# A change to a kernel

A Trainium2 kernel in raw Bass. Each change is traced through the code before it is run; then its result is given, and at the end why.

## The inputs

From the reference program:

~~~python
D_MODEL = 2048
BATCH = 1
SEQ = 256
DEPTH = 1
HG_HEADS = 16
HG_KDIM = 128
HG_VDIM = D_MODEL // HG_HEADS
HG_FDIM = HG_HEADS * HG_KDIM
HG_VWIDTH = HG_HEADS * HG_VDIM
HG_CHUNK = 64
MLA_HEADS = 16
Q_LORA = 512
KV_LORA = 512
QK_NOPE = 128
QK_ROPE = 64
V_DIM = 128
QK_DIM = QK_NOPE + QK_ROPE
ROPE_THETA = 10000.0
ATTN_BLOCK = 128
FF_MULT = 256
D_FF = ((8 * D_MODEL + 3 * FF_MULT - 1) // (3 * FF_MULT)) * FF_MULT
N_MOD = 6
EPS = 1e-6
IN_SIZES = (HG_FDIM, HG_FDIM, HG_VWIDTH, HG_VWIDTH,
            Q_LORA, KV_LORA, QK_ROPE,
            D_MODEL, D_MODEL)
IN_WIDTH = sum(IN_SIZES)
kernel_name = "hybrid_hgrn2_mla_swiglu_sandwich_adaln"
_drawn_inputs = setup_inputs
def setup_inputs(seed: int = 0) -> dict:
    key = jax.random.key(seed)
    ks = jax.random.split(key, 24)
    f32 = jnp.float32
    def nrm(k, shape, scale):
        return jax.random.normal(k, shape, f32) * scale
    def gain(k, shape):
        return 1.0 + 0.02 * jax.random.normal(k, shape, f32)
    L = DEPTH
    x = jax.random.normal(ks[0], (BATCH, SEQ, D_MODEL), f32)
    c = jax.random.normal(ks[1], (BATCH, D_MODEL), f32)
    offset = jax.random.randint(ks[2], (BATCH, 1), 0, 4096, dtype=jnp.int32)
    positions = (jnp.arange(SEQ, dtype=jnp.int32)[None, :] + offset).astype(jnp.int32)
    return {
        "x": x,
        "c": c,
        "positions": positions,
        "w_ada": nrm(ks[3], (L, D_MODEL, N_MOD * D_MODEL), 0.5 * D_MODEL ** -0.5),
        "b_ada": nrm(ks[4], (L, N_MOD * D_MODEL), 0.01),
        "g_pre_mix": gain(ks[5], (L, D_MODEL)),
        "w_in": nrm(ks[6], (L, D_MODEL, IN_WIDTH), D_MODEL ** -0.5),
        "lb_logits": nrm(ks[7], (DEPTH + 1, HG_FDIM), 0.1),
        "g_hg_out": gain(ks[8], (L, HG_VDIM)),
        "w_o_hg": nrm(ks[9], (L, HG_VWIDTH, D_MODEL), HG_VWIDTH ** -0.5),
        "g_q_lora": gain(ks[10], (L, Q_LORA)),
        "w_uq": nrm(ks[11], (L, Q_LORA, MLA_HEADS * QK_DIM), Q_LORA ** -0.5),
        "g_kv_lora": gain(ks[12], (L, KV_LORA)),
        "w_ukv": nrm(ks[13], (L, KV_LORA, MLA_HEADS * (QK_NOPE + V_DIM)), KV_LORA ** -0.5),
        "w_o_mla": nrm(ks[14], (L, MLA_HEADS * V_DIM, D_MODEL), (MLA_HEADS * V_DIM) ** -0.5),
        "w_out": nrm(ks[15], (L, D_MODEL, D_MODEL), D_MODEL ** -0.5),
        "g_post_mix": gain(ks[16], (L, D_MODEL)),
        "g_pre_ffn": gain(ks[17], (L, D_MODEL)),
        "w_gate_up": nrm(ks[18], (L, D_MODEL, 2 * D_FF), D_MODEL ** -0.5),
        "w_down": nrm(ks[19], (L, D_FF, D_MODEL), D_FF ** -0.5),
        "g_post_ffn": gain(ks[20], (L, D_MODEL)),
    }
def setup_inputs(seed=0):
    import zlib
    import numpy as np
    out = dict(_drawn_inputs(seed))
    spreads = {}
    factors = {'b_ada': 3.388,
     'g_pre_mix': 7.182,
     'lb_logits': 8.0,
     'g_hg_out': 8.0,
     'g_q_lora': 8.0,
     'g_kv_lora': 8.0,
     'g_post_mix': 8.0,
     'g_pre_ffn': 21.473,
     'g_post_ffn': 34.071}
    for name, (base, spread) in spreads.items():
        noise = np.random.default_rng([zlib.crc32(name.encode()), seed]).standard_normal(out[name].shape)
        drawn = base * np.exp(spread * noise) if base else spread * noise
        out[name] = __import__('jax').numpy.asarray(drawn.astype(out[name].dtype))
    for name, factor in factors.items():
        out[name] = (out[name] * factor).astype(out[name].dtype)
    return out
~~~

## The kernel

This version passes the check below. Parts that the changes do not touch are left out, as marked.

~~~python
from contextlib import ExitStack
import concourse.bass as bass
from concourse import mybir
F32 = mybir.dt.float32
F32R = mybir.dt.float32r
I32 = mybir.dt.int32
U8 = mybir.dt.uint8
ACT = mybir.ActivationFunctionType
ALU = mybir.AluOpType
AX = mybir.AxisListType
P = 128
TT = 2
T = TT * P
D = 2048
KD = D // P
NW = 512
KC = 2
GD = D // NW
CD = KD // KC
HPG = NW // P
# ... lines 21 to 25 left out
CR = NW // P // KC
# ... lines 27 to 31 left out
RING = 4
AHEAD = RING - 1
# ... lines 34 to 56 left out
class Place:
    def __init__(self, chunk, group, chunks=0, groups=0, i=0):
        self.chunk, self.group, self.chunks, self.groups, self.i = chunk, group, chunks, groups, i
    def slot(self, c):
        return (self.chunk + c) % RING
    def turn(self, c):
        return (self.chunk + c) // RING + self.i * (self.chunks // RING)
    def through(self, c):
        return self.i * self.chunks + (self.chunk + c + 1)
    def pair(self, g):
        return (self.group + g) % 2
    def starts(self, c):
        return self.chunks == 0 and self.chunk + c < RING
    def fresh(self, g):
        return self.groups == 0 and self.group + g < 2
    def freed(self, g):
        return self.i * (self.groups // 2) + (self.group + g) // 2
def build(nc, x, vectors, consts, masks, positions, ada0, ada1, ada2, ga_bias, post_rows, w_start, w_kr, w_uqn, w_uqr, w_uk, w_uv, w_hf,
          w_hq, w_hi, w_hg, w_omla, w_ohg, w_out, w_gate, w_up, w_down, out):
    ctx = ExitStack()
    with ctx:
        def sb(name, shape, dt=F32):
            return ctx.enter_context(nc.sbuf_tensor(name, shape, dt))
        raw = sb("raw", [P, RING, KC * NW])
        whi = sb("whi", [P, RING, KC * NW], F32R)
        wlo = sb("wlo", [P, RING, KC * NW], F32R)
        ada_raw = sb("ada_raw", [P, 2, KC * NW])
        ada_acc = sb("ada_acc", [P, ADA_W])
        hT_hi = sb("hT_hi", [P, KD, T], F32R)
        hT_lo = sb("hT_lo", [P, KD, T], F32R)
# ... lines 87 to 94 left out
        yb, ya = gate[:, 0], gate[:, 1]
        x2 = att[:]
        stage = sb("stage", [P, TT, NW])
        side = sb("side", [P, TT, NW])
# ... lines 99 to 101 left out
        dec = sb("dec", [P, 2, 2 * HPG * P])
# ... lines 103 to 119 left out
        stat = sb("stat", [P, 40])
        sums = sb("sums", [P, TT, GD])
        ident = con[:, K_ID:K_ID + P]
        ones = con[:, K_ONE:K_ONE + P]
        PS = ctx.enter_context(nc.psum_tensor("PS", [P, 8, NW], F32))
        XA, XB = 4, 6
# ... lines 126 to 129 left out
        post_gain = [mixed[:, i] for i in range(2)]
# ... lines 131 to 137 left out
        all_dec = dec[:].rearrange("p a b -> p (a b)")
# ... lines 139 to 159 left out
        def pairs(t, kp):
            return t[:, 2 * kp:2 * kp + 2, :].rearrange("p k t -> p (k t)")
# ... lines 162 to 168 left out
        def sig(name):
            if name not in sems:
                sems[name] = ctx.enter_context(nc.semaphore(name))
            return sems[name]
        raw_loaded = [sig(f"raw_loaded{s}") for s in range(RING)]
        ada_loaded = [sig(f"ada_loaded{s}") for s in range(ADA_SLOTS)]
        pair_free = [sig("pair_free0"), sig("pair_free1")]
        hi_ready, lo_ready, multiplied = sig("hi_ready"), sig("lo_ready"), sig("multiplied")
# ... lines 177 to 183 left out
        def freed_by(p, groups):
            return (groups - p + 1) // 2
# ... lines 186 to 196 left out
        N_ST = GD * CD
        B_OH, G_OH = B_OM + N_ST, G_OM + GD
        B_OUT, G_OUT = B_OH + N_ST, G_OH + GD
        B_FF, G_FF = B_OUT + N_ST, G_OUT + GD
# ... lines 201 to 213 left out
        E_UP, E_DOWN, E_LAST = CD, 2 * CD, F_N
# ... lines 215 to 228 left out
        KP = KD // 2
        HALF = KP // 2
        def row_bank(u):
            return (XB, XB + 1, 2 * place_tail.pair(I_HI), 2 * place_tail.pair(I_HI) + 1)[u] if u < HALF else XA + u % 2 if u < KP else XA + u % 4
        def row_home(u):
            stage_i, kp = divmod(u, KP)
            if stage_i == 0:
                return (rT_hi, rT_lo, kp) if kp < HALF else (hT_hi, hT_lo, kp)
            if stage_i == 1:
                return (hT_hi, hT_lo, kp) if kp < HALF else (rT_hi, rT_lo, kp - HALF)
            return (hT_hi, hT_lo, (kp + HALF) % KP)
        def row_freed(u):
            stage_i, kp = divmod(u, KP)
            if stage_i == 0:
                return place_lead.through(T_HF - 1) + (NG - 1) * T_N if kp < HALF else place_tail.through(T_UQ - 1)
# ... lines 244 to 249 stand in the diff
            sp.dma_start(vec[:], vectors).then_inc(sig("vectors_loaded"), 16)
            sp.dma_start(pos[:], positions).then_inc(sig("positions_loaded"), 16)
            sp.dma_start(con[:], consts).then_inc(sig("constants_loaded"), 16)
            def load_ada0(a):
                if a >= ADA_SLOTS:
                    sp.wait_ge(ada_step, a - ADA_SLOTS + 1)
                sp.dma_start(ada0_slot[a % ADA_SLOTS], ada0[a]).then_inc(ada_loaded[a % ADA_SLOTS], 16)
            sp.dma_start(yb, x).then_inc(sig("x_loaded"), 16)
            for a in range(KD):
                load_ada0(a)
            def load(pl, c, src, width=NW):
                if not pl.starts(c):
                    sp.wait_ge(lo_ready, pl.through(c) - RING)
                sp.dma_start(raw[:, pl.slot(c), 0:KC * width], src).then_inc(raw_loaded[pl.slot(c)], 16)
# ... lines 264 to 303 left out
            for pl, w, steps, first in ((place_om, w_omla, ADA_OM, S_OM), (place_oh, w_ohg, ADA_OH, S_OH)):
                for c in range(N_ST):
# ... lines 306 to 308 left out
                    if pl is place_oh and c == CD:
                        sp.wait_ge(sig("rows_transposed"), KP)
                        sp.dma_start(x2, x).then_inc(sig("x_again"), 16)
            for c in range(N_ST):
                load(place_out, c, w_out[c // CD, c % CD])
                if c == CD:
                    sp.wait_ge(sig("rows_transposed"), 3 * KP)
                    sp.dma_start(last_sum, ga_bias).then_inc(sig("bias_loaded"), 16)
                    sp.dma_start(post_gain[1], post_rows).then_inc(sig("rows_loaded"), 16)
            first = Place(B_FF, G_FF)
# ... lines 319 to 346 left out
            for tt in range(TT):
                for h in range(2):
                    sp.wait_ge(sig("x_final"), tt * GD + 2 * h + 2)
                    cols = slice(h * 2 * NW, (h + 1) * 2 * NW)
                    sp.dma_start(out[:, tt, cols], x2[:, tt, cols]).then_inc(sig("stored"), 16)
            sp.wait_ge(sig("stored"), 16 * TT * 2)
        @block.scalar
        def _(act):
            def high(pl, c, width=NW):
                act.wait_ge(raw_loaded[pl.slot(c)], (pl.turn(c) + 1) * 16)
                if not pl.starts(c):
                    act.wait_ge(multiplied, pl.through(c) - RING)
                w = KC * width
                nc.scalar.activation(whi[:, pl.slot(c), 0:w], raw[:, pl.slot(c), 0:w], ACT.Copy)\
                  .then_inc(hi_ready, 1)
            def from_pair(pl, g, c, dst, func=ACT.Copy, free=True, done=None):
                act.wait_ge(multiplied, pl.through(c))
                p = pl.pair(g)
                i = nc.scalar.activation(dst, banks(2 * p), func)
                i.then_inc(pair_free[p] if free else sig(done), 1)
            def square_sum(src, junk, to):
                return nc.scalar.activation(junk, src, ACT.Square, accum_out=to)
# ... lines 369 to 376 left out
            for tt in range(TT):
                if tt:
                    act.wait_ge(sig("x_squared"), tt)
                square_sum(yb[:, tt], gate[:, 1, tt], stat[:, tt:tt + 1]).then_inc(sig("x_squared"), 1)
# ... lines 381 to 384 left out
            for kp in range(KD // 2):
                act.wait_ge(sig("x_transposed"), kp + 1)
                nc.scalar.activation(xT[:, kp], PS[:, kp % 4, :], ACT.Copy).then_inc(sig("xT_copied"), 1)
            pl = place_c()
            def scale_quarter(n):
                act.wait_ge(sig("scale_h_ready"), n + 1)
                for kp in range(n * KP_Q, (n + 1) * KP_Q):
# ... lines 392 to 397 left out
                    nc.scalar.activation(pairs(hT_hi, kp), xT[:, kp], ACT.Copy).then_inc(sig("h_high"), 1)
            def summed(j):
                g = (PH - 1) * SG + j
                act.wait_ge(pair_free[pl.pair(g)], pl.freed(g) + 1)
# ... lines 402 to 440 left out
            nc.scalar.activation(krT[:].rearrange("p v t -> p (v t)"), PS[:, XA, :], ACT.Copy).then_inc(sig("krT_copied"), 1)
            gate_sigmoid(2 * GD - 1)
            def rows_high(u):
                hi, _, kp = row_home(u)
                act.wait_ge(sig("rows_transposed"), u + 1)
                act.wait_ge(multiplied, row_freed(u))
                gain = vec[:, C_GHG:C_GHG + 1] if u // KP == 1 else 1.0
                nc.scalar.activation(pairs(hi, kp), PS[:, row_bank(u), :], ACT.Copy, scale=gain).then_inc(sig("rows_high"), 1)
            def recur(pl, t, g):
# ... lines 450 to 455 left out
                if t == 4:
                    act.wait_ge(sig("hq_transposed"), g + 1)
                    nc.scalar.activation(qT[:], by_tile(XA), ACT.Sigmoid).then_inc(sig("q_sigmoid"), 1)
# ... lines 459 to 470 left out
                if t == DECAY[-1] + 1:
                    act.wait_ge(sig("cross_scored"), g + 1)
                    nc.scalar.activation(pTx, by_tile(XB)[:, HPG:], ACT.Copy).then_inc(sig("cross_copied"), 1)
                if t == T_UQ + 2:
                    from_pair(pl, I_HG, T_UQ - 1, side[:], ACT.Sigmoid, False, "og_sigmoid")
                if t == T_OSQ:
                    act.wait_ge(sig("o_summed"), g + 1)
                    nc.scalar.activation(dec[:, 0, :], flat_banks(XB), ACT.Square).then_inc(sig("o_squared"), 1)
            def attention(pl, t, g, back):
# ... lines 480 to 483 left out
                if t == 24:
                    act.wait_ge(sig("q_transposed"), g + 1)
                    nc.scalar.activation(qT[:], by_tile(XA), ACT.Copy).then_inc(sig("qT_copied"), 1)
# ... lines 487 to 489 left out
                if t == 27:
                    act.wait_ge(sig("k_transposed"), g + 1)
                    nc.scalar.activation(kT[:], by_tile(XB), ACT.Copy).then_inc(sig("kT_copied"), 1)
# ... lines 493 to 496 left out
                if t == 30:
                    act.wait_ge(sig("scored"), g + 1)
                    nc.scalar.activation(prob[:, :, 1, :], by_tile(XB)[:, 0:HPG], ACT.Copy).then_inc(sig("scores_copied"), 1)
                if t == 32:
                    act.wait_ge(sig("max_ready"), g + 1)
                    for h in range(HPG):
                        for tt in range(TT):
                            cols = prob[:, h, tt:1 + 2 * tt, :]
                            at = tt * HPG + h
                            nc.scalar.activation(cols, cols, ACT.Exp, bias=stat[:, 16 + at:17 + at], scale=SCALE,
                                                 accum_out=stat[:, 24 + at:25 + at]).then_inc(sig("exps"), 1)
                if t == 35:
                    act.wait_ge(sig("p_transposed"), g + 1)
                    nc.scalar.activation(pT[:], by_tile(XA), ACT.Copy).then_inc(sig("p_copied"), 1)
                    nc.scalar.activation(pTx, by_tile(XB)[:, 0:HPG], ACT.Copy).then_inc(sig("p_copied"), 1)
# ... lines 512 to 545 left out
            for c in range(N_ST):
                high(place_oh, c)
                for u in {15: (16, 17), 23: (18, 19), 31: (20, 21)}.get(c, ()):
                    rows_high(u)
            pl = place_out
            def copy_gain(which):
                act.wait_ge(sig("gain_spread"), which + 1)
                for i in range(2):
                    nc.scalar.activation(post_gain[which][:, i * 2 * NW:(i + 1) * 2 * NW], flat_banks(XA + 2 * i), ACT.Copy)\
                      .then_inc(sig("gain_copied"), 1)
            def square_out(j):
                act.wait_ge(multiplied, pl.through((j + 1) * CD - 1))
                for tt in range(TT):
                    if j or tt:
                        act.wait_ge(sig("y_squared"), j * TT + tt)
# ... lines 561 to 567 stand in the diff
                    rows_high(22)
                    rows_high(23)
                if i == 2 and j:
# ... lines 571 to 597 stand in the diff
            for c in range(CD, CD + 3):
                high(first, c)
            from_pair(first, 0, CD - 1, stage[:], ACT.Sigmoid, False, "ff_sigmoid")
            for c in range(CD + 3, 2 * CD):
                high(first, c)
            with act.Fori(1, NF - 1) as n:
                pl = place_ff(n)
                for c in range(7):
                    high(pl, c)
                hidden_high(n)
                for c in range(7, CD + 3):
                    high(pl, c)
                from_pair(pl, 0, CD - 1, stage[:], ACT.Sigmoid, False, "ff_sigmoid")
                for c in range(CD + 3, F_N):
                    high(pl, c)
            pl = place_end
            for c in range(E_LAST + GD * CR):
                high(pl, c)
# ... lines 616 to 624 left out
            for n in range(2):
                p = pl.pair(2 + GD + n)
                act.wait_ge(pair_free[p], pl.freed(2 + GD + n) + 1)
# ... lines 628 to 635 left out
        def _(pool):
            def power(src, width, name, count=0):
                pool.wait_ge(sig(name + "_mean"), count + 1)
                nc.gpsimd.tensor_tensor(src, src, con[:, K_POW:K_POW + width], ALU.pow)\
                  .then_inc(sig(name + "_rsqrt"), 1)
            pool.wait_ge(sig("constants_loaded"), 16)
            power(stat[:, 0:TT], TT, "trunk")
            for j in range(2):
                power(stat[:, 4 + 2 * j:6 + 2 * j], TT, "c", j)
            pool.wait_ge(sig("kr_multiplied"), 1)
            with pool.Fori(0, NG) as g:
                for L in range(len(LEVELS) + 1):
                    if L == 0:
                        pool.wait_ge(sig("b_ready"), g * 8 + 8)
                    if L >= 2:
# ... lines 651 to 663 stand in the diff
                p = pl.pair(g)
                for c in range(a, b):
                    if c == 0 and not pl.fresh(g):
                        pe.wait_ge(pair_free[p], pl.freed(g))
                    pe.wait_ge(lo_ready, pl.through(c0 + c))
                    s = pl.slot(c0 + c)
                    for tt in range(TT):
                        for k in range(KC):
                            kt = kt0 + c * KC + k
                            tok = slice(tt * P, (tt + 1) * P)
                            cols = slice(k * width, (k + 1) * width)
                            o = PS[:, 2 * p + tt, 0:width]
                            start, stop = c == 0 and k == 0, c == n - 1 and k == KC - 1
                            nc.tensor.matmul(o, hi[:, kt, tok], whi[:, s, cols], start=start, stop=False)
                            nc.tensor.matmul(o, hi[:, kt, tok], wlo[:, s, cols], start=False, stop=False)
                            last = nc.tensor.matmul(o, lo[:, kt, tok], whi[:, s, cols], start=False, stop=stop)
                    last.then_inc(multiplied, 1)
# ... lines 681 to 693 left out
            def attend():
                for h in range(HPG):
                    cols = slice(h * P, (h + 1) * P)
# ... lines 697 to 714 left out
            def sum_quarter(q):
                pe.wait_ge(ada_step, KD * (q + 1))
                sum_rows(quarter_sum[q % 2], XA, q * (ADA_W // P)).then_inc(sig("ada0_summed"), 1)
            def kr_multiply():
                pe.wait_ge(sig("kr_loaded"), 16)
                for tt in range(TT):
                    for k in range(KD):
                        o = PS[:, XB + tt, 0:ROPE]
                        at = (k % 2) * T + tt * P
# ... lines 724 to 728 left out
            for n in range(PH):
                for j in range(SG):
# ... lines 731 to 736 left out
                    if n == PH - 1:
                        if j == 3:
                            kr_multiply()
                        if j == 4:
                            pe.wait_ge(sig("c_normed"), TT)
                            transpose_group(stage, XA).then_inc(sig("c_transposed"), 1)
                        if j == 6:
                            pe.wait_ge(sig("kr_rotated"), 1)
                            pe.wait_ge(sig("c_normed"), 2 * TT)
                            transpose_group(side, XB).then_inc(sig("c_transposed"), 1)
# ... lines 747 to 777 left out
            def recur(pl, t, g):
                if t == 1:
                    pe.wait_ge(pair_free[pl.pair(-1)], pl.freed(-1) + 1)
                    pe.wait_ge(sig("mods_read"), g + 1)
                    transpose_group(side, XA).then_inc(sig("hq_transposed"), 1)
# ... lines 783 to 816 left out
            def attention(pl, t, g, back, total):
                if t == 21:
                    pe.wait_ge(sig("krT_copied"), 1)
                    pe.wait_ge(pair_free[pl.pair(I_UQ)], pl.freed(I_UQ) + 1)
                    transpose_group(stage, XA).then_inc(sig("q_transposed"), 1)
                if t == 24:
                    if back is not None:
                        pe.wait_ge(sig("o_normed"), back + 1)
                    pe.wait_ge(pair_free[pl.pair(I_UK)], pl.freed(I_UK) + 1)
# ... lines 826 to 862 left out
                if t == 38:
                    pe.wait_ge(sig("att_scaled"), g + 1)
                    pe.wait_ge(pair_free[pl.pair(I_HF)], pl.freed(I_HF) + 1)
# ... lines 866 to 875 left out
            for t in range(T_UQ):
# ... lines 877 to 881 left out
                if t == 11:
                    pe.wait_ge(pair_free[place_tail.pair(I_HI)], place_tail.freed(I_HI) + 1)
# ... lines 884 to 892 left out
            def stage_step(stage_i, pl, c):
                j, kp = divmod(c, CD)
                hi, lo, home = row_home(stage_i * KP + kp)
                if j == 0:
                    pe.wait_ge(sig("rows_low"), stage_i * KP + kp + 1)
# ... lines 898 to 910 left out
            for c in range(N_ST):
# ... lines 912 to 915 left out
                    transpose_rows(u)
                if c == 23:
                    pe.wait_ge(ada_step, ADA0 + 2 * S_OH + 2 * ADA_N)
                    for r, acc in enumerate(ada_sum):
                        last = sum_rows(acc, XA + 1, r * HPG)
                    last.then_inc(sig("ada_summed"), 1)
            def spread_gain(which):
                pe.wait_ge(sig("gain_diagonal"), which * KD)
                for k in range(KD):
                    last = nc.tensor.matmul(PS[:, XA + k // 4, (k % 4) * P:][:, 0:P], ones,
                                            diagonal(k),
# ... lines 927 to 945 stand in the diff
                        last = nc.tensor.matmul(PS[:, XA + kp % 4, (j * TT + tt) * P:][:, 0:P],
# ... lines 947 to 959 stand in the diff
                transpose_group(stage, XA).then_inc(sig("ff_transposed"), 1)
            def channel(n, with_gain):
                pl = place_ff(n)
                if with_gain:
                    pe.wait_ge(ada_step, ADA0 + 2 * S_FF + 4 * FF_ADA)
                    pe.wait_ge(sig("ff_low"), FF_ADA)
                    for j in range(GD):
                        last = nc.tensor.matmul(PS[:, XA + j, :], ones, last_sum[:, j * NW:(j + 1) * NW], start=True, stop=True)
                    last.then_inc(sig("gain_spread"), 1)
                multiply(pl, 0, CD, 0, 0, 4, hT_hi, hT_lo)
                if with_gain:
                    pe.wait_ge(sig("gain_rows"), 2)
                hidden_transposed(pl)
                multiply(pl, 0, CD, 0, 4, CD, hT_hi, hT_lo)
# ... lines 974 to 986 left out
            for j in range(GD):
                multiply(pl, 2 + j, CR, E_DOWN + j * CR, 0, CR, oT_hi, oT_lo)
                if j == 1:
                    pe.wait_ge(pair_free[pl.pair(1)], pl.freed(1) + 1)
                    transpose_group(stage, XA).then_inc(sig("ff_transposed"), 1)
# ... lines 992 to 994 left out
            for tt in range(TT):
                for j in range(2, GD):
                    p = pl.pair(2 + GD + j)
                    if tt == 0:
                        pe.wait_ge(pair_free[p], pl.freed(2 + GD + j))
                    for c in range(CR):
                        at = E_LAST + j * CR + c
                        pe.wait_ge(lo_ready, pl.through(at))
                        s = pl.slot(at)
                        for k in range(KC):
                            kt = c * KC + k
                            tok = slice(tt * P, (tt + 1) * P)
                            cols = slice(k * NW, (k + 1) * NW)
# ... lines 1008 to 1014 left out
        def _(dve):
            def low(pl, c, width=NW):
                dve.wait_ge(hi_ready, pl.through(c))
                w = KC * width
                s = pl.slot(c)
                nc.vector.tensor_tensor(wlo[:, s, 0:w], raw[:, s, 0:w], whi[:, s, 0:w].bitcast(F32), ALU.subtract)\
                  .then_inc(lo_ready, 1)
# ... lines 1022 to 1036 left out
            def piece(at, n, bank, count):
                dve.wait_ge(sig("ada_summed"), count + 1)
# ... lines 1039 to 1047 left out
            nc.vector.tensor_tensor(lb[:, 1], l0, lb[:, 0], ALU.subtract).then_inc(sig("lb_step"), 1)
            nc.vector.tensor_tensor(lb[:, 2], l1, lb[:, 0], ALU.subtract).then_inc(sig("lb_step"), 1)
# ... lines 1050 to 1061 left out
            nc.vector.tensor_scalar(turns, turns, -ROUND, None, ALU.add).then_inc(sig("angle_step"), 1)
# ... lines 1063 to 1068 left out
            def rsqrt_of(src, n, name, count=0, between=None):
                nc.vector.tensor_scalar(src, src, 1.0 / n, EPS, ALU.mult, ALU.add).then_inc(sig(name + "_mean"), 1)
                if between:
                    between()
                dve.wait_ge(sig(name + "_rsqrt"), count + 1)
            dve.wait_ge(sig("c_silu"), 1)
            def shift_and_scale(n):
                w = NW // P
                dve.wait_ge(sig("ada0_summed"), n + 1)
                nc.vector.tensor_tensor(
# ... lines 1079 to 1081 left out
                    ALU.add).then_inc(sig("mods0"), 1)
# ... lines 1083 to 1087 left out
            def quarter_low(n):
                for kp in range(n * KP_Q, (n + 1) * KP_Q):
# ... lines 1090 to 1092 left out
                    nc.vector.tensor_tensor(pairs(hT_lo, kp), xT[:, kp], pairs(hT_hi, kp).bitcast(F32),
                                            ALU.subtract).then_inc(sig("h_low"), 1)
# ... lines 1095 to 1102 left out
            def tables():
# ... lines 1104 to 1106 left out
                nc.vector.tensor_scalar(cos[:], cos[:], -2.0, 1.0, ALU.mult, ALU.add).then_inc(sig("cos_step"), 1)
                dve.wait_ge(sig("lb_exp"), 1)
                nc.vector.tensor_tensor(lb[:, 3], lb[:, 1], lb[:, 2], ALU.add).then_inc(sig("lb_step"), 1)
# ... lines 1110 to 1114 left out
                nc.vector.tensor_scalar(lb[:, 2], lb[:, 1], -1.0, 1.0, ALU.mult, ALU.add).then_inc(sig("lb_step"), 1)
# ... lines 1116 to 1197 left out
            def rows_low(u):
                hi, lo, kp = row_home(u)
                dve.wait_ge(sig("rows_high"), u + 1)
                rows, high = PS[:, row_bank(u), :], pairs(hi, kp).bitcast(F32)
# ... lines 1202 to 1207 left out
            def attention(pl, t, g, back, at):
# ... lines 1209 to 1215 left out
                if t == 30:
                    dve.wait_ge(sig("scored"), g + 1)
                    nc.vector.tensor_tensor(prob[:, :, 0:3:2, :], by_tile(XA).rearrange("p (h two) s -> p h two s", two=2),
                                            con[:, K_NEG:K_NEG + P].unsqueeze(1).unsqueeze(1).broadcast_to([P, HPG, 2, P]),
                                            ALU.add).then_inc(sig("scores_masked"), 1)
# ... lines 1221 to 1228 left out
                if t == 36:
                    dve.wait_ge(sig("exps"), g * 8 + 8)
                    nc.vector.reciprocal(stat[:, 24:32], stat[:, 24:32]).then_inc(sig("sums_inverted"), 1)
# ... lines 1232 to 1242 left out
            def recur(pl, t, g):
# ... lines 1244 to 1248 left out
                if t == 5:
                    dve.wait_ge(sig("q_sigmoid"), g + 1)
                    nc.vector.tensor_tensor(qT[:], qT[:], by_tile(XA), ALU.mult).then_inc(sig("q_ready"), 1)
# ... lines 1252 to 1285 left out
                if t == T_OG:
                    dve.wait_ge(sig("og_sigmoid"), g + 1)
                    p = pl.pair(I_HG)
                    nc.vector.tensor_tensor(side[:], side[:], banks(2 * p), ALU.mult).then_inc(pair_free[p], 1)
                if t == T_ON:
                    dve.wait_ge(sig("o_squared"), g + 1)
                    nc.vector.tensor_reduce(stat[:, 32:40], dec[:, 0].rearrange("p (i s) -> p i s", s=P), AX.X,
                                            ALU.add).then_inc(sig("o_square_sum"), 1)
# ... lines 1294 to 1299 left out
                    dve.wait_ge(pair_free[pl.pair(I_HG)], pl.freed(I_HG) + 1)
                    nc.vector.tensor_tensor(mixed[:, :, bass.ds(g * NW, NW)], dec[:, 1].rearrange("p (t c) -> p t c", t=TT),
                                            side[:], ALU.mult).then_inc(sig("o_gated"), 1)
# ... lines 1303 to 1326 left out
            def gated(pl, which, n):
                dve.wait_ge(sig("gate_ready"), 2 * GD)
                dve.wait_ge(multiplied, pl.through((n + 1) * CD - 1))
                p = pl.pair(n)
                cols = start_sum[2 + which * GD + n]
                nc.vector.tensor_tensor(cols, banks(2 * p), cols, ALU.mult).then_inc(pair_free[p], 1)
                if which:
                    dve.wait_ge(pair_free[p], pl.freed(n) + 1)
                    nc.vector.tensor_tensor(start_sum[2 + n], start_sum[2 + n], cols, ALU.add).then_inc(sig("merges"), 1)
# ... lines 1336 to 1364 left out
                dve.wait_ge(sig("gain_ready"), which)
                for k in range(KD):
                    nc.vector.tensor_scalar(diagonal(k), ident, gain_y[:, k:k + 1], None, ALU.mult)\
                      .then_inc(sig("gain_diagonal"), 1)
            pl = place_out
            def gain_pair(j):
                dve.wait_ge(multiplied, pl.through((j + 1) * CD - 1))
                p = pl.pair(j)
                dve.wait_ge(sig("gain_copied"), 2)
                dve.wait_ge(sig("y_squared"), (j + 1) * TT)
                nc.vector.tensor_tensor(ya[:, :, j * NW:(j + 1) * NW], banks(2 * p),
# ... lines 1376 to 1382 stand in the diff
                    rows_low(22)
                    rows_low(23)
                    make_gain(1, C_GPOST, GA_M)
                    nc.vector.scalar_tensor_tensor(out=scale_h[:], in0=mods[:, SC_F:SC_F + KD], scalar=1.0,
                                                   in1=vec[:, C_GPRE2:C_GPRE2 + KD], op0=ALU.add, op1=ALU.mult)\
# ... lines 1388 to 1422 stand in the diff
                nc.vector.tensor_tensor(stage[:], stage[:], banks(2 * p), ALU.mult).then_inc(pair_free[p], 1)
            def hidden_low(n, lo=oT_lo, hi=oT_hi):
                dve.wait_ge(sig("ff_high"), n)
                nc.vector.tensor_tensor(lo, by_ktile(XA), hi.bitcast(F32), ALU.subtract)\
                  .then_inc(sig("ff_low"), 1)
            def silu_gate(pl, n):
                dve.wait_ge(sig("ff_sigmoid"), n)
                p = pl.pair(0)
                nc.vector.tensor_tensor(stage[:], stage[:], banks(2 * p), ALU.mult).then_inc(pair_free[p], 1)
            for c in range(CD, 2 * CD):
                low(first, c)
                if c == CD + 3:
                    silu_gate(first, 1)
            def channel(n, with_ada, with_gain=False):
                pl = place_ff(n)
                for c in range(F_N):
                    low(pl, c)
                    if c == 3:
                        hidden(pl)
                    if c == 4 and with_gain:
                        dve.wait_ge(sig("gain_spread"), 2)
                        dve.wait_ge(sig("rows_loaded"), 16)
                        for j in range(2):
                            cols = post_gain[1][:, j * 2 * NW:(j + 1) * 2 * NW]
                            nc.vector.tensor_tensor(cols, cols, flat_banks(XA + 2 * j), ALU.mult).then_inc(sig("gain_rows"), 1)
# ... lines 1448 to 1457 left out
                    if with_ada and c in ADA_FF:
# ... lines 1459 to 1463 left out
                        nc.vector.scalar_tensor_tensor(out=acc, in0=ada_raw[:, q % 2],
                                                       scalar=csilu[:, bass.ds(n * 2 + (q // 2 - 2), 1)], in1=acc,
                                                       op0=ALU.mult, op1=ALU.add).then_inc(ada_step, 1)
# ... lines 1467 to 1470 left out
            def add_last(j):
                dve.wait_ge(multiplied, pl.through(E_LAST + j * CR + CR - 1))
                cols = slice(j * NW, (j + 1) * NW)
                p = pl.pair(2 + GD + j)
                nc.vector.tensor_tensor(ya[:, :, cols], ya[:, :, cols], banks(2 * p), ALU.add).then_inc(pair_free[p], 1)
                dve.wait_ge(pair_free[p], pl.freed(2 + GD + j) + 1)
            def add_rows(j, tt):
                cols = slice(j * NW, (j + 1) * NW)
# ... lines 1479 to 1481 left out
            def gain_last(j):
                cols = slice(j * NW, (j + 1) * NW)
                dve.wait_ge(sig("y2_squared"), (j + 1) * TT)
                dve.wait_ge(sig("gain_rows"), 2)
                nc.vector.tensor_tensor(ya[:, :, cols], ya[:, :, cols], post_gain[1][:, cols].unsqueeze(1)
                                        .broadcast_to([P, TT, NW]), ALU.mult).then_inc(sig("y2_gained"), 1)
            def gain_rows(j, tt):
                cols = slice(j * NW, (j + 1) * NW)
                nc.vector.tensor_tensor(ya[:, tt, cols], ya[:, tt, cols], post_gain[1][:, cols], ALU.mult)\
                  .then_inc(sig("y2_gained"), 1)
            for c in range(E_LAST + GD * CR):
# ... lines 1493 to 1502 left out
                if j in (0, 2, 4, 6):
                    j //= 2
                    add_pair(pl, 2 + j, E_DOWN + j * CR + CR - 1, ya[:, :, j * NW:(j + 1) * NW])
                if c == E_DOWN + 7:
                    hidden_low(NF, eT_lo, eT_hi)
                if c == E_LAST + 4:
                    add_last(0)
                if c == E_LAST + 6:
                    add_last(1)
            gain_last(0)
            gain_last(1)
            for tt in range(TT):
                for j in range(2, GD):
                    add_rows(j, tt)
# ... lines 1517 to 1524 stand in the diff
                    nc.vector.scalar_tensor_tensor(out=x2[:, tt, cols], in0=ya[:, tt, cols],
                                                   scalar=stat[:, 12 + tt:13 + tt], in1=x2[:, tt, cols],
                                                   op0=ALU.mult, op1=ALU.add).then_inc(sig("x_final"), 1)
def _by_columns(w, width=NW):
    k, n = w.shape
    return w.reshape(k // (KC * P), KC, P, n // width, width).transpose(3, 0, 2, 1, 4)\
            .reshape(n // width, k // (KC * P), P, KC * width)
def _by_rows(w):
    k, n = w.shape
    return w.reshape(k // NW, CR, KC, P, n // NW, NW).transpose(0, 4, 1, 3, 2, 5)\
            .reshape(k // NW, n // NW, CR, P, KC * NW)
def _columns(a):
    return a.reshape(-1, P).T
def kernel(x, c, positions, w_ada, b_ada, g_pre_mix, w_in, lb_logits, g_hg_out, w_o_hg, g_q_lora, w_uq,
# ... lines 1539 to 1566 left out
    at = 4 * D
# ... lines 1568 to 1599 left out
~~~

## The check

Each version is built for the chip and then run in the instruction-level simulator with its race detector on. The run must end, and the outputs must be finite and agree with the reference within bounds. A version can fail by a data race, a semaphore race, a deadlock, NaN or inf, wrong values, a read of memory that it has not written, or a refusal by the build. The simulator fills memory that was never written with NaN and refuses most reads of bytes that still belong to an earlier tile.

## Change 1, to the kernel above

~~~diff
--- before.py
+++ after.py
@@ -244,6 +244,15 @@
             if stage_i == 1:
                 return place_tail.through(T_UQ - 1) if kp < HALF else place_om.through(N_ST - CD + kp - HALF)
             return place_om.through(N_ST - 1) if kp < HALF else place_oh.through(N_ST - CD + kp - HALF)
+        H2 = [(kp, slice(tt * P, (tt + 1) * P)) for tt in range(TT) for kp in range(4)] + [(kp, slice(0, T)) for kp in range(4, KP)]
+        def h2_staged(u):
+            n = H2[u][1].stop - H2[u][1].start
+            return dec[:, u % 2, 0:2 * n]
+        def h2_part(t, u):
+            kp, tok = H2[u]
+            return t[:, 2 * kp:2 * kp + 2, tok]
+        def by_two(f):
+            return f.rearrange("p (k t) -> p k t", k=2)
         block = ctx.enter_context(nc.Block())
         @block.sync
         def _(sp):
@@ -561,7 +570,7 @@
                     nc.scalar.activation(dec[:, 0, 0:NW], PS[:, 2 * pl.pair(j) + tt, :], ACT.Square,
                                          accum_out=sums[:, tt, j:j + 1])\
                       .then_inc(sig("y_squared"), 1)
-            for c in range(GD * CD + AHEAD):
+            for c in range(GD * CD):
                 high(pl, c)
                 j, i = divmod(c, CD)
                 if c == 4:
@@ -571,27 +580,55 @@
                     square_out(j - 1)
                 if i == 3 and j == 1:
                     copy_gain(0)
-            for tt in range(TT):
-                act.wait_ge(sig("x_mixed"), tt + 1)
+            first = Place(B_FF, G_FF)
+            junk = side[:].rearrange("p t c -> p (t c)")
+            def square_out_rows(tt):
                 if tt:
-                    act.wait_ge(sig("x2_squared"), tt)
-                square_sum(x2[:, tt], all_dec, stat[:, 10 + tt:11 + tt]).then_inc(sig("x2_squared"), 1)
-            first = Place(B_FF, G_FF)
-            for kp in range(KD // 2):
-                if kp == 0 or kp > AHEAD:
-                    high(first, max(kp, AHEAD))
+                    act.wait_ge(multiplied, pl.through(N_ST - 1))
+                    act.wait_ge(sig("x2_squared"), 2)
+                else:
+                    act.wait_ge(sig("out_rows"), 1)
+                act.wait_ge(sig("y_squared"), (GD - 1) * TT + tt)
+                nc.scalar.activation(junk[:, 0:NW], PS[:, 2 * pl.pair(GD - 1) + tt, :], ACT.Square,
+                                     accum_out=sums[:, tt, GD - 1:GD]).then_inc(sig("y_squared"), 1)
+            def square_x2(tt, i):
+                act.wait_ge(sig("x_mixed"), 2 * tt + i + 1)
+                act.wait_ge(sig("y_squared"), (GD - 1) * TT + tt + 1)
+                if tt or i:
+                    act.wait_ge(sig("x2_squared"), 2 * tt + i)
+                square_sum(x2[:, tt, i * 2 * NW:(i + 1) * 2 * NW], junk, sums[:, tt, i:i + 1]).then_inc(sig("x2_squared"), 1)
+            def h2_high(u):
+                kp, tok = H2[u]
                 act.wait_ge(sig("scale_h_ready"), PH + 1)
-                act.wait_ge(sig("x2_transposed"), kp + 1)
-                if kp >= 2:
-                    act.wait_ge(sig("h2_low"), kp - 1)
+                act.wait_ge(sig("x2_transposed"), u + 1)
+                if u >= 2:
+                    act.wait_ge(sig("h2_low"), u - 1)
                 for j in range(2):
                     k = 2 * kp + j
-                    nc.scalar.activation(dec[:, kp % 2, j * T:(j + 1) * T], PS[:, XA + kp % 4, j * T:(j + 1) * T],
+                    nc.scalar.activation(by_two(h2_staged(u))[:, j], PS[:, XA + kp % 4, j * T + tok.start:j * T + tok.stop],
                                          ACT.Identity, scale=scale_h[:, k:k + 1], bias=mods[:, SH_F + k:SH_F + k + 1])\
                       .then_inc(sig("h2_scaled"), 1)
-                act.wait_ge(sig("h2_scaled"), 2 * kp + 2)
-                nc.scalar.activation(pairs(hT_hi, kp), dec[:, kp % 2, 0:NW], ACT.Copy)\
-                  .then_inc(sig("h2_high"), 1)
+                act.wait_ge(sig("h2_scaled"), 2 * u + 2)
+                nc.scalar.activation(h2_part(hT_hi, u), by_two(h2_staged(u)), ACT.Copy).then_inc(sig("h2_high"), 1)
+            square_out_rows(0)
+            high(first, 0)
+            high(first, 1)
+            square_x2(0, 0)
+            square_x2(0, 1)
+            square_out_rows(1)
+            high(first, 2)
+            h2_high(0)
+            h2_high(1)
+            square_x2(1, 0)
+            h2_high(2)
+            square_x2(1, 1)
+            h2_high(3)
+            high(first, 3)
+            for u in range(4, 8):
+                h2_high(u)
+            for u in range(8, len(H2)):
+                high(first, u - 4)
+                h2_high(u)
             def hidden_high(n, to=oT_hi):
                 act.wait_ge(sig("ff_transposed"), n)
                 nc.scalar.activation(to, by_ktile(XA), ACT.Copy).then_inc(sig("ff_high"), 1)
@@ -651,13 +688,13 @@
                         pool.wait_ge(sig("decayed"), g * 8 + (L - 1))
                     differences(nc.gpsimd, L).then_inc(sig("diffs"), 1)
                 power(stat[:, 32:40], TT * HPG, "o", g)
-            power(stat[:, 8:8 + TT], TT, "trunk", 1)
-            pool.wait_ge(sig("x_mixed"), TT)
-            power(stat[:, 10:10 + TT], TT, "trunk", 2)
-            pool.wait_ge(sig("h2_low"), KP)
+            for tt in range(TT):
+                power(stat[:, 8 + tt:9 + tt], 1, "trunk", 1 + 2 * tt)
+                power(stat[:, 10 + tt:11 + tt], 1, "trunk", 2 + 2 * tt)
+            pool.wait_ge(sig("h2_low"), len(H2))
             nc.gpsimd.memset(ya, 0.0).then_inc(sig("sums_zeroed"), 1)
             for tt in range(TT):
-                power(stat[:, 12 + tt:13 + tt], 1, "trunk", 3 + tt)
+                power(stat[:, 12 + tt:13 + tt], 1, "trunk", 5 + tt)
         @block.tensor
         def _(pe):
             def multiply(pl, g, n, c0, a, b, hi, lo, width=NW, kt0=0):
@@ -927,19 +964,44 @@
                                             start=True, stop=True)
                 last.then_inc(sig("gain_spread"), 1)
             pl = place_out
-            for c in range(N_ST):
+            def multiply_rows(pl, g, n, c0, c, tt, hi, lo, kt0=0):
+                p = pl.pair(g)
+                if c == 0 and tt == 0:
+                    pe.wait_ge(pair_free[p], pl.freed(g))
+                pe.wait_ge(lo_ready, pl.through(c0 + c))
+                s = pl.slot(c0 + c)
+                for k in range(KC):
+                    kt = kt0 + c * KC + k
+                    tok = slice(tt * P, (tt + 1) * P)
+                    cols = slice(k * NW, (k + 1) * NW)
+                    o = PS[:, 2 * p + tt, :]
+                    start, stop = c == 0 and k == 0, c == n - 1 and k == KC - 1
+                    nc.tensor.matmul(o, hi[:, kt, tok], whi[:, s, cols], start=start, stop=False)
+                    nc.tensor.matmul(o, hi[:, kt, tok], wlo[:, s, cols], start=False, stop=False)
+                    last = nc.tensor.matmul(o, lo[:, kt, tok], whi[:, s, cols], start=False, stop=stop)
+                return last
+            for c in range(N_ST - RING):
                 if c == CD:
                     spread_gain(1)
                 stage_step(2, pl, c)
                 if c == 1:
                     transpose_rows(22)
                     transpose_rows(23)
+            for tt in range(TT):
+                for kp in range(CD - RING, CD):
+                    hi, lo, home = row_home(2 * KP + kp)
+                    last = multiply_rows(pl, GD - 1, CD, (GD - 1) * CD, kp, tt, hi, lo, kt0=KC * (home - kp))
+                    if tt:
+                        last.then_inc(multiplied, 1)
+                if tt == 0:
+                    last.then_inc(sig("out_rows"), 1)
             pe.wait_ge(sig("gain_copied"), 2)
-            def transpose_x2(kp):
+            def transpose_x2(u):
+                kp, tok = H2[u]
                 if kp >= 4:
-                    pe.wait_ge(sig("h2_scaled"), 2 * (kp - 3))
+                    pe.wait_ge(sig("h2_scaled"), 2 * (kp + 1))
                 for j in range(2):
-                    for tt in range(TT):
+                    for tt in range(tok.start // P, tok.stop // P):
                         if kp == 0 and j == 0:
                             pe.wait_ge(sig("rms_diagonal"), tt + 1)
                         k = 2 * kp + j
@@ -947,13 +1009,21 @@
                                                 x2[:, tt, k * P:(k + 1) * P], by_rms[:, tt], start=True, stop=True)
                 last.then_inc(sig("x2_transposed"), 1)
             first = Place(B_FF, G_FF)
-            for kp in range(4):
-                transpose_x2(kp)
-            for c in range(CD):
+            for u in range(4):
+                transpose_x2(u)
+            for c in range(4):
+                if c == 3:
+                    for u in range(4, 8):
+                        transpose_x2(u)
                 pe.wait_ge(sig("h2_low"), c + 1)
+                multiply_rows(first, 0, CD, 0, c, 0, hT_hi, hT_lo)
+            for c in range(4):
+                pe.wait_ge(sig("h2_low"), 4 + c + 1)
+                multiply_rows(first, 0, CD, 0, c, 1, hT_hi, hT_lo).then_inc(multiplied, 1)
+                transpose_x2(8 + c)
+            for c in range(4, CD):
+                pe.wait_ge(sig("h2_low"), 4 + c + 1)
                 multiply(first, 0, CD, 0, c, c + 1, hT_hi, hT_lo)
-                if c + 4 < KP:
-                    transpose_x2(c + 4)
             multiply(first, 1, CD, CD, 0, CD, hT_hi, hT_lo)
             def hidden_transposed(pl):
                 pe.wait_ge(pair_free[pl.pair(-1)], pl.freed(-1) + 1)
@@ -1376,7 +1446,7 @@
                                         post_gain[0][:, j * NW:(j + 1) * NW].unsqueeze(1)
                                         .broadcast_to([P, TT, NW]), ALU.mult)\
                   .then_inc(pair_free[p], 1)
-            for c in range(AHEAD, GD * CD + AHEAD):
+            for c in range(AHEAD, GD * CD):
                 low(pl, c)
                 j, i = divmod(c, CD)
                 if c == 5:
@@ -1388,35 +1458,64 @@
                       .then_inc(sig("scale_h_ready"), 1)
                 if i == 3 and j:
                     gain_pair(j - 1)
-            gain_pair(GD - 1)
-            def reciprocal_rms(at, count, between=None):
-                nc.vector.tensor_reduce(stat[:, at:at + TT], sums[:], AX.X, ALU.add)\
+            def gain_rows_out(tt):
+                if tt:
+                    dve.wait_ge(multiplied, pl.through(N_ST - 1))
+                else:
+                    dve.wait_ge(sig("out_rows"), 1)
+                cols = slice((GD - 1) * NW, GD * NW)
+                p = pl.pair(GD - 1)
+                nc.vector.tensor_tensor(ya[:, tt, cols], PS[:, 2 * p + tt, :], post_gain[0][:, cols], ALU.mult)\
+                  .then_inc(pair_free[p] if tt else sig("y_scaled"), 1)
+            def y_rms(tt):
+                dve.wait_ge(sig("y_squared"), (GD - 1) * TT + tt + 1)
+                nc.vector.tensor_reduce(stat[:, 8 + tt:9 + tt], sums[:, tt], AX.X, ALU.add).then_inc(sig("squares_summed"), 1)
+                dve.wait_ge(sig("squares_summed"), 2 * tt + 1)
+                rsqrt_of(stat[:, 8 + tt:9 + tt], D, "trunk", 1 + 2 * tt, lambda: gain_rows_out(tt))
+            def mix_x2(tt, i):
+                cols = slice(i * 2 * NW, (i + 1) * 2 * NW)
+                nc.vector.scalar_tensor_tensor(out=x2[:, tt, cols], in0=ya[:, tt, cols], scalar=stat[:, 8 + tt:9 + tt],
+                                               in1=x2[:, tt, cols], op0=ALU.mult, op1=ALU.add).then_inc(sig("x_mixed"), 1)
+            def x2_rms(tt, between=None):
+                dve.wait_ge(sig("x2_squared"), 2 * tt + 2)
+                nc.vector.tensor_reduce(stat[:, 10 + tt:11 + tt], sums[:, tt, 0:2], AX.X, ALU.add)\
                   .then_inc(sig("squares_summed"), 1)
-                dve.wait_ge(sig("squares_summed"), 1 if count == 1 else 2)
-                rsqrt_of(stat[:, at:at + TT], D, "trunk", count, between)
-            reciprocal_rms(8, 1)
-            dve.wait_ge(sig("x_again"), 16)
-            dve.wait_ge(pair_free[0], freed_by(0, G_FF))
-            dve.wait_ge(pair_free[1], freed_by(1, G_FF))
-            for tt in range(TT):
-                nc.vector.scalar_tensor_tensor(out=x2[:, tt], in0=ya[:, tt], scalar=stat[:, 8 + tt:9 + tt],
-                                               in1=x2[:, tt], op0=ALU.mult, op1=ALU.add)\
-                  .then_inc(sig("x_mixed"), 1)
-            dve.wait_ge(sig("x2_squared"), TT)
-            rsqrt_of(stat[:, 10:10 + TT], D, "trunk", 2)
-            for tt in range(TT):
+                dve.wait_ge(sig("squares_summed"), 2 * tt + 2)
+                rsqrt_of(stat[:, 10 + tt:11 + tt], D, "trunk", 2 + 2 * tt, between)
                 nc.vector.tensor_scalar(by_rms[:, tt], ident, stat[:, 10 + tt:11 + tt], None, ALU.mult)\
                   .then_inc(sig("rms_diagonal"), 1)
+            first = Place(B_FF, G_FF)
+            def h2_low(u):
+                dve.wait_ge(sig("h2_high"), u + 1)
+                nc.vector.tensor_tensor(h2_part(hT_lo, u), by_two(h2_staged(u)), h2_part(hT_hi, u).bitcast(F32), ALU.subtract)\
+                  .then_inc(sig("h2_low"), 1)
+            y_rms(0)
+            dve.wait_ge(sig("x_again"), 16)
+            dve.wait_ge(sig("y_scaled"), 1)
+            dve.wait_ge(pair_free[0], freed_by(0, G_FF))
+            dve.wait_ge(pair_free[1], freed_by(1, G_FF) - 1)
+            mix_x2(0, 0)
+            mix_x2(0, 1)
+            low(first, 0)
+            x2_rms(0)
+            y_rms(1)
+            dve.wait_ge(pair_free[1], freed_by(1, G_FF))
+            mix_x2(1, 0)
+            low(first, 1)
+            h2_low(0)
+            mix_x2(1, 1)
+            h2_low(1)
+            low(first, 2)
+            h2_low(2)
+            x2_rms(1)
+            h2_low(3)
+            low(first, 3)
             dve.wait_ge(sig("scale_h_ready"), PH + 1)
-            def h2_low(kp):
-                dve.wait_ge(sig("h2_high"), kp + 1)
-                nc.vector.tensor_tensor(pairs(hT_lo, kp), dec[:, kp % 2, 0:NW], pairs(hT_hi, kp).bitcast(F32),
-                                        ALU.subtract).then_inc(sig("h2_low"), 1)
-            first = Place(B_FF, G_FF)
-            for kp in range(KD // 2):
-                if kp == 0 or kp > AHEAD:
-                    low(first, max(kp, AHEAD))
-                h2_low(kp)
+            for u in range(4, 8):
+                h2_low(u)
+            for u in range(8, len(H2)):
+                low(first, u - 4)
+                h2_low(u)
             def hidden(pl, c=-1, g=-1):
                 dve.wait_ge(multiplied, pl.through(c))
                 p = pl.pair(g)
@@ -1517,8 +1616,8 @@
                 dve.wait_ge(sig("y2_squared"), 2 * TT + 2 * tt + 2)
                 nc.vector.tensor_reduce(stat[:, 12 + tt:13 + tt], sums[:, tt], AX.X, ALU.add)\
                   .then_inc(sig("squares_summed"), 1)
-                dve.wait_ge(sig("squares_summed"), 2 + tt)
-                rsqrt_of(stat[:, 12 + tt:13 + tt], D, "trunk", 3 + tt, lambda: [gain_rows(j, tt) for j in range(2, GD)])
+                dve.wait_ge(sig("squares_summed"), 5 + tt)
+                rsqrt_of(stat[:, 12 + tt:13 + tt], D, "trunk", 5 + tt, lambda: [gain_rows(j, tt) for j in range(2, GD)])
                 for n in range(GD):
                     cols = slice(n * NW, (n + 1) * NW)
                     dve.wait_ge(sig("y2_gained"), 2 * (tt + 1) + min(n - 1, 2) if n >= 2 else 2)
~~~

### Trace

1. Hunks in order.
- Helpers: `H2` units, `h2_staged` (dec), `h2_part`, `by_two`.
- ACT out loop: shortened by AHEAD.
- ACT tail: `square_out_rows`, `square_x2` (junk = side, writes sums), `h2_high`, explicit `high(first, ·)`.
- Pool: four width-1 powers, `h2_low` wait of `len(H2)`, final powers at 5+tt.
- PE: `multiply_rows`, out tail by row tile, `out_rows`, `transpose_x2` by unit, first FF chunks by row tile.
- DVE loop: shortened by AHEAD.
- DVE tail: `gain_rows_out`, `y_rms`, `mix_x2`, `x2_rms`, `y_scaled`.
- Final `squares_summed` and trunk counts.

2. Constants: KD=16, KC=2, CD=8, GD=4, N_ST=32, KP=8, HALF=4, RING=4. `H2` has 4+4+4=12 units: 0..3 are rows 0:128 of kp 0..3, 4..7 are rows 128:256 of kp 0..3, and 8..11 are full kp 4..7. `h2_staged` is 256 or 512 floats of a 1024-float dec half. In bounds, and `by_two(...)[:, j]` has 128 or 256 columns, matching the PSUM slice.

3. Do the shortened loops lose a chunk? ACT formerly ran c=32..34 as first 0..2, with `square_out(3)` at c=34. Now `high(first,0..3)` is explicit, u=8..11 takes 4..7, and the next loop starts at CD=8. `square_out` runs for j=0,1,2 and leaves y_squared=6; `square_out_rows(0)` waits 6 and `(1)` waits 7. DVE has `low(first,0..3)`, then 4..7. `gain_pair` covers 0..2, and `gain_rows_out` covers group 3. Every chunk appears once, in order.

4. PE out tail: chunks 28..31, with kp 4..7 and homes 0..3. kt0=2*(home-kp)=-8, so kt = -8+2*kp+k gives 0..7. Stop falls at kp=7, k=1. Does holding four slots block? `high(pl,31)` needs multiplied through chunk 27, available after `range(N_ST - RING)`. `high(first,0)` needs chunk 28's increment, given in the tt=1 pass. No cycle there.

5. Banks of group 3: tt=0 is in 2p, and PE goes on in 2p+1 while ACT reads 2p. DVE reads 2p only after `y_squared` 7, so ACT and DVE do not meet. For tt=1, ACT waits multiplied and DVE waits y_squared 8. Ordered on both sides.

6. `pair_free`: `mix_x2(0,·)` waits `freed_by(0, G_FF)` and `freed_by(1, G_FF) - 1`. This needs group GD-1 on pair 1, hence G_FF even. G_OM's definition is left out, so the parity cannot be confirmed. With G_FF even, the -1 exactly excludes `gain_rows_out(1)`; `y_scaled` covers row 0 of that group, and the full count is waited before `mix_x2(1,0)`.

7. Counts. squares_summed: `y_rms(0)` 1, `x2_rms(0)` 2, `y_rms(1)` 3, `x2_rms(1)` 4, final waits 5 and 6. Trunk means: Pool counts 1,2,3,4,5,6 match DVE's 1+2tt, 2+2tt, 5+tt in order. No shift.

8. sums reuse: `square_x2(0,0)` overwrites sums[:,0,0]. Its x_mixed 1 wait follows the `y_rms(0)` reduce and Pool's result. Row 1 uses sums[:,1], guarded the same way. junk in side: the successive ACT writes wait y_squared 6; y_squared 7; x2_squared 1; x2_squared 2; then y_squared 8 and x2_squared 2; then x2_squared 3. Each waits for the previous write. Aliases of side in left-out lines cannot be checked.

9. Interlock, run by hand.
- DVE: y_rms(0), mixes 0, low 0, x2_rms(0), y_rms(1), mix(1,0), low 1, h2_low 0, mix(1,1), h2_low 1, low 2, h2_low 2, x2_rms(1), h2_low 3, low 3.
- ACT: out 0, high 0, high 1, square (0,0), (0,1), out 1, high 2, h2_high 0, 1, square (1,0), h2_high 2, square (1,1), h2_high 3, high 3.
- h2_high(0) needs x2_transposed 1, from rms_diagonal 1, given in x2_rms(0).
- h2_high(2) needs h2_low 1, which DVE performs before mix(1,1). square(1,1) needs x_mixed 4, after h2_low(0). h2_low(2) needs h2_high(2), before square(1,1).
- PE before unit 4 needs h2_low 3 and lo_ready for chunk 2, both earlier than x2_rms(1) on DVE.
All are satisfiable.

10. Overwrite of hT_hi: h2_high(0) writes kt 0..1, which out chunk 28 reads, but ACT has passed `multiplied, pl.through(N_ST - 1)`. Units 4..7 write rows 128:256 while PE reads rows 0:128 of the same kt. Bytes are disjoint.

11. Staging: dec[:, u%2] is reused after h2_low u-1, the release by unit u-2. The last write to dec as square junk precedes y_squared 6. Pool's memset of ya waits h2_low 12, after all mixes.

12. x2: PE reads row 0 after rms_diagonal 1, downstream of both squares and mixes of row 0; row 1 after rms_diagonal 2. by_rms rows are distinct.

13. PSUM XA+kp reuse. Units 8..11 wait h2_scaled 10,12,14,16, exactly through units 4..7. Do units 4..7 wait for units 0..3 to be read from the same banks? They are issued at `if c == 3`, before the h2_low 4 wait, so h2_low 3 covers units 0,1,2. Unit 7 writes bank XA+3, columns 128:256 and 384:512; unit 3's ACT reads use columns 0:128 and 256:384. rms_diagonal 2 comes from x2_rms(1), which follows square_x2(1,1) but not h2_high(3). So no semaphore orders these two bank accesses.

14. How close is that gap? The bytes are disjoint, and a start flag clears bits rather than data. After square_x2(1,1), ACT goes directly to unit 3's two 128-column reads, its h2_low 2 and x2_transposed 4 needs being already met or near. PE must meanwhile await a reduce, the mean, Pool's power, and diagonal row 1, then transpose units 4,5,6. The Trainium skill's PSUM page makes collision a simultaneous same-bank, same-quadrant access; here overlap is unlikely, though only timing separates them. A checker that demands bank-level ordering would report it.

15. FF chunks: tt=0 of 0..3 has no increment, tt=1 increments each, so `high(first,4)` unlocks after chunk 0. Row 1 waits h2_low 5..8, and chunks 4..7 wait 9..12, matching units 4..11. Group 1 waits the pair released by `gain_rows_out(1)`. The counts reach 8 chunks.

16. Weighing: no certain value, memory or waiting fault appears. The riskiest new access is unit 7's write beside unit 3's read in XA+3; disjoint columns and the longer rms_diagonal 2 chain keep it from harm, but no line strictly orders it. Hidden G_OM parity and aliases of side are lesser risks. The forecast is a pass, with a data race the main alternative.

Verdict before the run: it passes the check (chance of passing: 62 in 100).

### Result

The version failed with a data race.

~~~text
PsumBankConflict: PSUM bank conflict (core 0): PE WRITE(PS) and the earlier Activation READ(PS) both use PSUM bank 7, partitions 0-31, and nothing orders them: the earlier instruction is Activation instruction #621 and engine PE is only synchronized with Activation instructions through #619.
Prior Instruction I-2969 : ACT Activation out=[dt.float32@dec_set+1152:[[2048, 128], [1, 128]]] in=[dt.float32@PS_set+3840:[[4096, 128], [1, 128]], dt.float32@mods_set+55:[[96, 128], [1, 1]], dt.float32@scale_h_set+7:[[16, 128], [1, 1]], 0] func=ActivationFunctionType.Identity  update:S[h2_scaled]++1
Current Instruction I-7766 :  PE Matmult out=[dt.float32@PS_set+3712:[[4096, 128], [1, 128]]] in=[dt.float32@stage_set+128:[[1024, 128], [1, 128]], dt.float32@att_set+2816:[[4096, 128], [1, 128]]] start_tensor_calc=True stop_tensor_calc=True tile_size=(128, 128) tile_position=(0, 0) 
~~~

## Trying a fix

Step 13 found this. The message's `PS_set+3840` with `scale_h_set+7` is unit 3's `j=1` read by Activation #621; `PS_set+3712` with `att_set+2816` is unit 7's first PE write, in bank 7. PE knows Activation only through #619. `transpose_x2` must wait from unit 4 on, for units through `u - 4`.

~~~diff
--- before.py
+++ after.py
@@ -999,6 +999,6 @@
             def transpose_x2(u):
                 kp, tok = H2[u]
-                if kp >= 4:
-                    pe.wait_ge(sig("h2_scaled"), 2 * (kp + 1))
+                if u >= 4:
+                    pe.wait_ge(sig("h2_scaled"), 2 * (u - 3))
                 for j in range(2):
                     for tt in range(tok.start // P, tok.stop // P):
~~~

Units 4 to 7 now wait for 2, 4, 6 and 8, so unit 7 follows both reads of unit 3. Units 8 to 11 keep 10, 12, 14 and 16. No cycle arises: unit 3 needs only `x2_transposed` 4 and `h2_low` 2, both given earlier. Later increments come from the same Activation queue, after the counted ones. The remaining risk is a second fault behind this one, in aliases of `side` or the parity of `G_FF`. Chance of passing: 87 in 100.

The patched version passed the check.

The run confirms that order from unit 3's reads to unit 7's write is enough to pass; no chip ran the patched version. The patch cures the fault. "must wait from unit 4 on" is too wide: `h2_low` 3 already puts units 0 to 2 before unit 4, so the waits of 2, 4 and 6 add no order and only the 8 does. "unit 3 needs only" leaves out two needs: `scale_h_ready`, and its place in the queue behind `square_x2(1, 1)`, which waits for `x_mixed` 4. Neither depends on units 4 to 7, so no cycle arises. It gives up the overlap of unit 7's transposes with unit 3's reads; the split by row tile stays.

## Why change 1 failed

The deciding rule is the detector's: two engines that use one PSUM bank and the same partitions need an order between them, whichever columns they touch. The Trainium skill's PSUM page agrees: disjoint columns still collide when two engines access one bank and quadrant at once, without arbitration. Whether the accesses overlap on a chip is timing, not run.

Before the change, one `transpose_x2(kp)` filled a whole bank before ACT read it. Reuse began at kp 4, where `if kp >= 4:` stood.

The trace in hindsight. Step 13 reached the exact pair and ended correctly: "So no semaphore orders these two bank accesses." The false sentence is in step 16, and step 14 prepared it. The facts in step 14 hold, but it weighed an assumed time gap against a check that asks for an order, and treated the bank-level objection as a mere possibility. Step 16 then said "disjoint columns and the longer rms_diagonal 2 chain keep it from harm". Columns protect nothing under a rule by bank and quadrant, and the chain's length is not an order.

The check fails a version for a data race, and `if kp >= 4:` beside `kp, tok = H2[u]` shows the guard skipping units 4 to 7. The forecast should have followed step 13.

To carry over. When work on a PSUM bank is split so that the bank is written twice, recheck that some wait covers each new write against the earlier reads of its bank, and count a same-bank, same-quadrant pair on two engines as a fault unless a semaphore orders it, even with disjoint columns.
